# A change to a kernel

A Trainium2 kernel in Tile for eight cores. Each change is traced through the code before it is run; then its result is given, and at the end why.

## The inputs

From the reference program:

~~~python
D_MODEL = 1024
BATCH = 1
SEQ = 2048
DEPTH = 1
CHUNK = 64
MIX_WIDTH = D_MODEL
POOL_WIDTH = MIX_WIDTH // 2
POOL_WINDOWS = (2, 4, 8, 16)
POOL_GROUPS = len(POOL_WINDOWS)
POOL_GROUP_DIM = POOL_WIDTH // POOL_GROUPS
DN_WIDTH = MIX_WIDTH - POOL_WIDTH
DN_HEADS = 4
DN_HEAD_DIM = DN_WIDTH // DN_HEADS
CONV_K = 4
IN_COLS = POOL_WIDTH + 4 * DN_WIDTH + 2 * DN_HEADS
MEM_LEN = 256
XA_HEADS = 4
XA_HEAD_DIM = D_MODEL // XA_HEADS
D_FF = 4 * D_MODEL
EPS = 1e-6
kernel_name = "hymba_pool_gdn_memxattn_layer"
_drawn_inputs = setup_float32
def setup_float32(seed: int = 0) -> dict:
    key = jax.random.key(0)
    ks = jax.random.split(key, 24)
    def nrm(k, shape, scale):
        return jax.random.normal(k, shape, jnp.float32) * scale
    def gain(k, shape):
        return 1.0 + 0.05 * jax.random.normal(k, shape, jnp.float32)
    L = DEPTH
    return {
        "x": nrm(ks[0], (BATCH, SEQ, D_MODEL), 1.0),
        "mem": nrm(ks[1], (BATCH, MEM_LEN, D_MODEL), 1.0),
        "norm_mix_g": gain(ks[2], (L, D_MODEL)),
        "w_in": nrm(ks[3], (L, D_MODEL, IN_COLS), D_MODEL ** -0.5),
        "w_pool": nrm(ks[4], (L, POOL_GROUPS, POOL_GROUP_DIM, POOL_GROUP_DIM), POOL_GROUP_DIM ** -0.5),
        "pool_scale": gain(ks[5], (L, POOL_WIDTH)),
        "conv_w": nrm(ks[6], (L, CONV_K, 3 * DN_WIDTH), CONV_K ** -0.5),
        "a_log": jnp.log(jax.random.uniform(ks[7], (L, DN_HEADS), jnp.float32, 1.0, 16.0)),
        "dt_bias": 0.5 + 0.1 * jax.random.normal(ks[8], (L, DN_HEADS), jnp.float32),
        "dn_out_norm_g": gain(ks[9], (L, DN_HEAD_DIM)),
        "w_out": nrm(ks[10], (L, MIX_WIDTH, D_MODEL), MIX_WIDTH ** -0.5),
        "norm_xattn_g": gain(ks[11], (L, D_MODEL)),
        "mem_norm_g": gain(ks[12], (L, D_MODEL)),
        "w_xq": nrm(ks[13], (L, D_MODEL, D_MODEL), D_MODEL ** -0.5),
        "w_xk": nrm(ks[14], (L, D_MODEL, D_MODEL), D_MODEL ** -0.5),
        "w_xv": nrm(ks[15], (L, D_MODEL, D_MODEL), D_MODEL ** -0.5),
        "w_xo": nrm(ks[16], (L, D_MODEL, D_MODEL), D_MODEL ** -0.5),
        "norm_mlp_g": gain(ks[17], (L, D_MODEL)),
        "w_up": nrm(ks[18], (L, D_MODEL, D_FF), D_MODEL ** -0.5),
        "w_down": nrm(ks[19], (L, D_FF, D_MODEL), D_FF ** -0.5),
        "final_norm_g": gain(ks[20], (D_MODEL,)),
    }
def setup_float32(seed=0):
    import zlib
    import numpy as np
    out = dict(_drawn_inputs(seed))
    spreads = {}
    factors = {'dt_bias': 8.0,
     'dn_out_norm_g': 3.243,
     'norm_xattn_g': 8.0,
     'mem_norm_g': 8.0,
     'norm_mlp_g': 6.526}
    for name, (base, spread) in spreads.items():
        noise = np.random.default_rng([zlib.crc32(name.encode()), seed]).standard_normal(out[name].shape)
        drawn = base * np.exp(spread * noise) if base else spread * noise
        out[name] = __import__('jax').numpy.asarray(drawn.astype(out[name].dtype))
    for name, factor in factors.items():
        out[name] = (out[name] * factor).astype(out[name].dtype)
    return out
def setup_inputs():
    return {k: jnp.asarray(v).astype(jnp.bfloat16) for k, v in setup_float32(0).items()}
~~~

## The kernel

This version passes the check below. Parts that the changes do not touch are left out, as marked.

~~~python
import math
from collections import deque
from contextlib import ExitStack
import concourse.bass as bass
from concourse import mybir
from concourse.libnrt import PhysicalAddress, get_dma_mask_from_physical, logical_to_physical_core_id
AF = mybir.ActivationFunctionType
ALU = mybir.AluOpType
AX = mybir.AxisListType
BF = mybir.dt.bfloat16
F32 = mybir.dt.float32
HF = mybir.dt.float16
P = 128
NCORES = 8
ROWS = 256
HALO = 16
D = 1024
# ... lines 18 to 29 left out
def bc(ap, shape):
    while len(ap.shape) < len(shape):
        ap = ap.unsqueeze(len(ap.shape))
    return ap.to_broadcast(shape)
def mid(ap, n):
    a = ap.unsqueeze(1)
    return a.to_broadcast([a.shape[0], n, a.shape[2]])
# ... lines 37 to 39 left out
class Kernel:
    def __init__(self, tc, ins, outs, es):
        self.tc, self.nc, self.ins, self.out = tc, tc.nc, ins, outs[0]
        self.cp = es.enter_context(tc.sbuf_pool(name="const", bufs=1))
        self.wp = es.enter_context(tc.sbuf_pool(name="wts", bufs=6))
        self.keep = es.enter_context(tc.sbuf_pool(name="keep", bufs=1))
        self.np = es.enter_context(tc.sbuf_pool(name="norm", bufs=2))
        self.pp = es.enter_context(tc.psum_pool(name="ps", bufs=6))
        self.rr = 0
    def ps(self, shape, dtype=F32, tag="mm", bufs=None):
        return self.pp.tile(shape, dtype, tag=tag, name=tag, bufs=bufs or (6 if tag == "mm" else 2))
    def copy(self, out, in_, eng=None):
        if eng is None:
            self.rr ^= 1
            eng = "v" if self.rr else "s"
        if eng == "v":
            self.nc.vector.tensor_copy(out, in_)
        else:
            self.nc.scalar.copy(out, in_)
    def rstd_from(self, out, ss, scale, eps_tile, bias=0.0):
        n = ss.shape[0]
        t = self.np.tile([P, ss.shape[1]], F32, name="lnt", tag="lnt%d" % ss.shape[1])
        self.act(t[:n], ss, AF.Ln, bias=eps_tile[:n], scale=scale)
        self.act(out, t[:n], AF.Exp, scale=-0.5)
    def load_w(self, name, col0, ncols, k0=0, nk=8, pool=None, after=None):
        nc = self.nc
        w = (pool or self.wp).tile([P, nk, ncols], BF, tag="w", name="w")
        src = self.ins[name][0][k0 * P:(k0 + nk) * P, col0:col0 + ncols]
        ld = nc.sync.dma_start(w[:], src.rearrange("(k p) n -> p k n", p=P))
        if after is not None:
            self.tc.add_manual_dep(self.raw_inst(ld), after.name, mybir.DependencyInfo(
                mybir.DependencyClass.Sync, mybir.DependencyReason.DATA), reason="exchange first")
        return w
    def build(self):
# ... lines 74 to 85 left out
        with tc.sbuf_pool(name="late", bufs=1, reuse_waits="tile") as self.ap, \
                tc.sbuf_pool(name="lsmall", bufs=2, reuse_waits="tile") as self.sp, \
# ... lines 88 to 111 left out
        self.pid_s = nc.sync.partition_id()
        self.pid_v = nc.vector.partition_id()
    def bcast_load(self, name, n, pool=None, eng=None):
        t = (pool or self.cp).tile([P, n], BF, name="bc_" + name)
        src = self.ins[name]
        src = src[0:1, :] if len(src.shape) == 2 else src[:].unsqueeze(0)
        (eng or self.nc.gpsimd).dma_start(t[:], src.to_broadcast([P, n]))
        return t
    def load_inputs(self):
        nc, ins = self.nc, self.ins
        x = ins["x"]
        self.xt = self.ap.tile([P, 2, D], BF, name="xt")
        self.xh = self.ap.tile([HALO, D], BF, name="xh", tag="zs")
        self.cw = self.cp.tile([56, P], BF, name="cw")
# ... lines 126 to 153 stand in the diff
        nc, cp = self.nc, self.cp
        pool, vec = nc.gpsimd, nc.vector
        f = lambda name, shape, dt: cp.tile(shape, dt, name=name)
        self.eps = f("eps", [P, 1], F32)
# ... lines 158 to 168 left out
        vec.memset(negb[:], -1.0)
        self.oh = f("oh", [P, 8], F32)
        vec.tensor_copy(self.oh[:], tab[:, bass.ds(7 - self.pid_v, 8)])
# ... lines 172 to 177 stand in the diff
            pool.affine_select(out=t[:], in_=(src or self.onesb)[:], compare_op=op, fill=0.0,
                               base=base, pattern=pattern, channel_multiplier=mult)
            return t
        self.ident = select("ident", HF, ALU.is_equal, [[-1, P]], 0, 1)
        self.pw = cp.tile([P, HALO], F32, name="pw")
# ... lines 183 to 185 left out
        self.sl = select("sl", BF, ALU.is_gt, [[-1, P]], 0, 1)
# ... lines 187 to 197 left out
            self.level_mask(b)
        pt = self.ps([P, 56], HF, tag="tp")
# ... lines 200 to 205 stand in the diff
        pool.affine_select(out=self.m_inc[:], in_=self.onesb[:], compare_op=ALU.is_ge, fill=0.0,
                           base=0, pattern=[[1, P]], channel_multiplier=-1)
# ... lines 208 to 217 left out
    def make_diag(self, t, eng=None):
        for j in range(4):
            c = j * 12 + t
# ... lines 221 to 243 stand in the diff
        junk = self.np.tile([P, D], BF, name="junk", tag="junk" + eng, bufs=1)
        if eng == "s":
            nc.scalar.activation(junk[:n, :cols], src, AF.Square, accum_out=ss[:n])
        else:
# ... lines 248 to 310 stand in the diff
        for i in range(2):
            for k in range(8):
                nc.tensor.matmul(pb[:, i, :], lhsT=hT[:, k, HALO + i * P:HALO + (i + 1) * P], rhs=self.w_ba[:, k, :],
                                 start=(k == 0), stop=(k == 7))
        self.ba = self.ap.tile([P, 2, 8], F32, name="ba")
        nc.vector.tensor_copy(self.ba[:], pb[:])
    def fill(self, n=1):
        for _ in range(n):
            if self.pend:
                self.pend()
                self.pend = None
            if self.units:
                pe, self.pend = self.units.popleft()
                pe()
# ... lines 325 to 327 left out
    def unit(self, pe, ev=None):
        self.units.append((pe, ev))
    def proj_mm(self, w, h):
        pr = self.ps([P, HALO + ROWS])
        for k in range(8):
            self.nc.tensor.matmul(pr[:], lhsT=w[:, k, h * P:(h + 1) * P], rhs=self.hT[:, k, :],
                                  start=(k == 0), stop=(k == 7))
        return pr
# ... lines 336 to 348 left out
        raws, st = {}, {}
        def proj(h):
            def pe():
                if h % 2 == 0:
                    raws[h // 2] = self.raw_tile()
                st[h] = self.proj_mm(w, h)
            def ev():
                self.copy(raws[h // 2][:, h % 2, :], st[h][:], "s")
            return pe, ev
        def conv(hp):
            def pe():
                st["c", hp] = self.conv_mm(raws[hp], t0, hp)
            def ev():
                self.act(dst[:, hp * 2:hp * 2 + 2, :], st["c", hp][:], AF.Silu)
            return pe, ev
        return [proj(0), proj(1), proj(2), conv(0), proj(3), None, conv(1)]
    def z_units(self):
        nc, hT = self.nc, self.hT
        self.zs = self.ap.tile([P, 2, 512], HF, name="zs")
        st = {}
        def z(i):
            def pe():
                st[i] = self.ps([P, 512])
                for k in range(8):
                    nc.tensor.matmul(st[i][:], lhsT=hT[:, k, HALO + i * P:HALO + (i + 1) * P],
                                     rhs=self.w_z[:, k, :], start=(k == 0), stop=(k == 7))
            def ev():
                self.act(self.zs[:, i, :], st[i][:], AF.Silu)
            return pe, ev
        return [z(0), z(1)]
    def k_path(self):
# ... lines 380 to 386 stand in the diff
        kh = self.ap.tile([P, 4, ROWS], HF, name="h_k")
        raws = [self.raw_tile() for _ in range(2)]
# ... lines 389 to 394 left out
        def silu_k(hp, pc):
            sl = slice(hp * 2, hp * 2 + 2)
# ... lines 397 to 406 left out
        def norm_k(hp, sq):
            sl = slice(hp * 2, hp * 2 + 2)
# ... lines 409 to 415 left out
        p0 = self.proj_mm(self.w_k, 0)
        p1 = self.proj_mm(self.w_k, 1)
        ev_raw(0, p0)
# ... lines 419 to 425 stand in the diff
        self.act(ea[:], self.alog[:], AF.Exp)
        nc.scalar.activation(t3[:], t2[:], AF.Abs)
        self.act(t3[:], t3[:], AF.Exp, scale=-1.0)
# ... lines 429 to 437 left out
        for c in range(2):
            gt = sp.tile([P, 2, 4, P], BF, name="gt", tag="gt%d" % c, bufs=1)
# ... lines 440 to 443 left out
        for c in range(2):
            dtb = self.ap.tile([P, 4, P], HF, name="dtb%d" % c)
            nc.gpsimd.tensor_tensor(dtb[:], mid(self.m_str[:], 4), bc(beta[:, c, :], [P, 4, P]), ALU.mult)
# ... lines 447 to 460 stand in the diff
                nc.tensor.matmul(pg[:, m], lhsT=lt[:], rhs=ghl[:, s].rearrange("p c h -> p (c h)"),
                                 start=(s == 0), stop=(s == 1))
# ... lines 463 to 481 left out
        self.fill()
        norm_k(1, sq1)()
        for c in range(2):
# ... lines 485 to 490 stand in the diff
            for s in range(2):
# ... lines 492 to 496 left out
    def solve(self):
        nc, sp, apool = self.nc, self.sp, self.ap
        kh = self.hat["k"]
        C, H = (0, 1), range(4)
        cs = lambda c: slice(c * P, (c + 1) * P)
        LT, T, U, X = {}, {}, {}, {}
        self.act_set(SILU)
        for c in C:
# ... lines 505 to 512 left out
            nc.vector.tensor_tensor(U[c][:], mid(self.ident[:], 4), tmp[:], ALU.subtract)
        kd2 = apool.tile([P, 2, 4, P], HF, name="kd2", tag="c_k")
        vk2 = apool.tile([P, 2, 4, 2, P], HF, name="vk2", tag="mB")
# ... lines 516 to 521 stand in the diff
            T[c] = sp.tile([P, 4, P], HF, name="T", tag="T%d" % c, bufs=1)
            nc.scalar.copy(T[c][:], pt[:])
        kn = apool.tile([P, 2, 4, P], HF, name="kn", tag="uw2")
        vs = self.cs["v"]
        def kprep(c):
            pk = self.ps([P, 4, P], HF, tag="tp")
# ... lines 528 to 531 left out
            nc.gpsimd.tensor_tensor(self.kdec[c], kn[:, c], bc(self.eg[:, 1, c, :], [P, 4, P]), ALU.mult)
        def vprep(c):
            pv = self.ps([P, 4, P], HF, tag="tp")
# ... lines 535 to 545 stand in the diff
            comp = lambda t: t[:].rearrange("p h (m e) -> p (h m) e", e=b)
# ... lines 547 to 553 stand in the diff
                xo = X[c][:].rearrange("p h (m s e) -> p h m s e", s=2, e=b)[:, :, :, 0, :]
# ... lines 555 to 557 left out
            for c in C:
# ... lines 559 to 565 left out
                pu[c] = self.ps([P, 4, 64])
                nc.tensor.matmul(comp(pu[c]), lhsT=self.ident[:], rhs=half(U[c], 1), start=True, stop=False)
                for h in H:
# ... lines 569 to 587 stand in the diff
    def transitions(self):
        nc, sp, apool = self.nc, self.sp, self.ap
        kdec, vk, U, vs = self.kdec, self.vk, self.U, self.cs["v"]
        C, H = (0, 1), range(4)
        cs = lambda c: slice(c * P, (c + 1) * P)
        ei2 = self.ei2
        uw2 = apool.tile([P, 2, 4, 2, P], HF, name="uw2", tag="uw2")
        uw = self.uw = {c: uw2[:, c] for c in C}
        for c in C:
            for hp in range(2):
                pw = self.ps([P, 2, 2, P])
                for u in range(2):
                    h = hp * 2 + u
# ... lines 601 to 610 stand in the diff
        self.A0, self.B0 = A, B[0]
# ... lines 612 to 631 left out
        for pr in range(2):
            nc.scalar.copy(self.mine[:, pr, 0], p1[:, pr * 2:pr * 2 + 2, :])
            nc.vector.tensor_copy(self.mine[:, pr, 1], p2[:, pr * 2:pr * 2 + 2, :])
    def broadcast(self, every, mine):
        with self.tc.collective(replica_groups=GROUPS, shared_outs=[every], sems=1) as cc:
            (recv,) = cc.sems
            inc = cc.remote_dma_broadcast_einops(every, mine, remote_sem=recv, repeat="R p f -> S p R f")
            cc.wait_inc(recv, inc, acquire=[every])
    def exchange(self):
        nc, sp, apool, hT = self.nc, self.sp, self.ap, self.hT
        C, H = (0, 1), range(4)
        cs = lambda c: slice(c * P, (c + 1) * P)
# ... lines 644 to 654 stand in the diff
        pq = []
        for hp in range(2):
            s2 = cq[:, hp * 2:hp * 2 + 2, :]
# ... lines 658 to 662 left out
        for hp in range(2):
            ln = sp.tile([P, 2, ROWS], F32, name="lnq", tag="lnq", bufs=1)
            self.act(ln[:], pq[hp][:], AF.Ln, bias=self.eps[:])
# ... lines 666 to 690 stand in the diff
        while step < w:
            nx = sp.tile([P, W], F32, name="pw", tag="pw%d" % (g // 2))
            lo = 2 * step - 1
            e.tensor_tensor(nx[:, lo:W], src[:, lo:W], src[:, lo - step:W - step], ALU.add)
            src, step = nx, 2 * step
        u, pooled = self.pool_u[g], self.pooled
# ... lines 697 to 705 left out
    def attn(self, c):
        nc, H = self.nc, range(4)
        kh, qh = self.hat["k"], self.hat["q"]
        cs = slice(c * P, (c + 1) * P)
        pa = self.ps([P, 4, P])
        for h in H:
            nc.tensor.matmul(pa[:, h, :], lhsT=kh[:, h, cs], rhs=qh[:, h, cs], start=True, stop=True)
        self.attnT[c] = self.ap.tile([P, 4, P], HF, name="attnT%d" % c)
        nc.vector.tensor_tensor(self.attnT[c][:], pa[:], self.dt[c][:], ALU.mult)
    def out_map(self, c):
        nc, H = self.nc, range(4)
        p = self.ps([P, 4, P])
        for h in H:
            nc.tensor.matmul(p[:, h, :], lhsT=self.uw[c][:, h, 1, :], rhs=self.attnT[c][:, h, :], start=True, stop=True)
        self.qS[c] = self.sp.tile([P, 4, P], HF, name="qt%d" % c, tag="T%d" % c, bufs=1)
        nc.vector.tensor_tensor(self.qS[c][:], self.qg2[:, c], p[:], ALU.subtract)
    def out_map1(self):
        nc, H = self.nc, range(4)
        p = self.ps([P, 4, P])
        for h in H:
            nc.tensor.matmul(p[:, h, :], lhsT=self.A0[:, h, :], rhs=self.qS[1][:, h, :], start=True, stop=True)
        qa = self.sp.tile([P, 4, P], HF, name="qa1", tag="u1", bufs=1)
# ... lines 728 to 746 stand in the diff
        pk = self.ps([P, 256])
        for k in range(8):
            nc.tensor.matmul(pk[:], lhsT=self.w_xk[:, k, :], rhs=mT[:, k, :], start=(k == 0), stop=(k == 7))
        self.copy(mine[:, 0:256], pk[:], "s")
    def mem_v(self):
        nc, mT, mine = self.nc, self.mT, self.kvmine
        pv = self.ps([P, 2, P])
        for i in range(2):
            for k in range(8):
                nc.tensor.matmul(pv[:, i, :], lhsT=mT[:, k, i * P:(i + 1) * P], rhs=self.w_xv[:, k, :],
                                 start=(k == 0), stop=(k == 7))
        self.copy(mine[:, 256:512], pv[:].rearrange("p i d -> p (i d)"), "v")
        self.kv = self.keep.tile([P, 8, 512], HF, name="kvall")
        self.broadcast(self.kv[:], mine[:])
    def pool_out(self):
        nc = self.nc
        self.yT = self.keep.tile([P, 8, ROWS], HF, name="yT")
# ... lines 764 to 778 stand in the diff
        self.w_out = [self.load_w("w_out", j * 512, 512) for j in range(2)]
        self.hx = self.keep.tile([P, 2, D], F32, name="hx")
# ... lines 781 to 787 stand in the diff
            nc.tensor.matmul(pS[:], lhsT=self.ident[:], rhs=ab[pr][:, r, 1], start=True, stop=False)
            for u in range(2):
                nc.tensor.matmul(pS[:, u, :], lhsT=ab[pr][:, r, 0, u, :], rhs=S[r, pr][:, u, :],
                                 start=False, stop=(u == 1))
            t = sp.tile([P, 2, P], HF, name="S", tag="S%d" % pr, bufs=3)
            c = (nc.scalar.copy if pr else nc.vector.tensor_copy)(t[:], pS[:])
            if (r, pr) == (1, 1):
# ... lines 795 to 812 stand in the diff
            for pr in range(2):
                pick(r, pr)
            extra.popleft()()
# ... lines 816 to 823 stand in the diff
                nc.tensor.matmul(po[c][:, h, :], lhsT=self.attnT[c][:, h, :], rhs=self.uw[c][:, h, 0, :],
                                 start=True, stop=False)
                if c == 1:
                    nc.tensor.matmul(po[c][:, h, :], lhsT=self.qt1[:, h, :], rhs=self.B0[:, h, :],
                                     start=False, stop=False)
                nc.tensor.matmul(po[c][:, h, :], lhsT=self.qS[c][:, h, :], rhs=Sin[:, h, :], start=False, stop=True)
# ... lines 830 to 869 stand in the diff
        o = self.out[0].rearrange("(r i p) d -> i p r d", i=2, p=P)[i]
        pieces = list(zip(bounds, bounds[1:]))
        with tc.collective(replica_groups=GROUPS, shared_outs=[e[:] for e in every], sems=len(pieces) + 1) as cc:
            passed = cc.remote_sem_update_broadcast(cc.sems[-1]).ins.remote_sem_inc()
            for arm in tc.SwitchCoreId([ENG.Pool]):
# ... lines 875 to 880 left out
                for sem, e, (lo, hi) in zip(cc.sems, every, pieces):
                    if rank:
                        cc.remote_dma(e[:, rank - 1, :], y[(lo, hi)][:], remote_sem=sem, pid=pa.pnc,
# ... lines 884 to 887 left out
        for e, (lo, hi) in zip(every, pieces):
            nc.scalar.dma_start(o[:, 0, lo:hi], y[(lo, hi)][:])
            nc.sync.dma_start(o[:, 1:, lo:hi], e[:])
    def tail(self):
        nc, sp, apool = self.nc, self.sp, self.ap
# ... lines 893 to 902 left out
        pS, prn = {}, {}
# ... lines 904 to 910 left out
        def scores(i, hps=(0, 1)):
            if 0 in hps:
                pS[i] = (sp.tile([P, 4, 256], HF, name="pr", tag="pr"), sp.tile([P, 4], F32, name="sm", tag="sm"),
                         sp.tile([P, 4], F32, name="mx", tag="mx"))
            pr, sm, mx = pS[i]
            for hp in hps:
# ... lines 917 to 925 left out
                for u in range(2):
                    hh = hp * 2 + u
                    self.act(pr[:, hh, :], p[:, u, :], AF.Exp, scale=1.0 / 16.0, bias=mx[:, hh:hh + 1],
                             accum_out=sm[:, hh:hh + 1])
        def soft(i):
            pr, sm, _ = pS[i]
            rc = sp.tile([P, 4], F32, name="rc2", tag="rc2")
            nc.vector.reciprocal(rc[:], sm[:])
            prn[i] = sp.tile([P, 4, 256], HF, name="prn", tag="prn")
# ... lines 935 to 947 stand in the diff
                po = self.ps([P, 4, P])
# ... lines 949 to 1025 left out
class RowNorm:
    def __init__(self, kern, i):
        self.k, self.h = kern, kern.hx[:, i, :]
# ... lines 1029 to 1042 stand in the diff
        k, nc = self.k, self.k.nc
        s1 = k.np.tile([P, 1], F32, name="s1", tag="rs", bufs=8)
        rs = k.np.tile([P, 1], F32, name="rs", tag="rs", bufs=8)
# ... lines 1046 to 1048 left out
    def scale_cols(self, g, bounds):
        rs, y = self.rstd(), {}
        for lo, hi in zip(bounds, bounds[1:]):
# ... lines 1052 to 1055 left out
    def scale(self, g):
        k, nc = self.k, self.k.nc
        rs = self.rstd()
        self.hn = k.np.tile([P, D], HF, name="hn", tag="hn")
        for j in range(2):
            sl = slice(j * 512, (j + 1) * 512)
# ... lines 1062 to 1069 stand in the diff
~~~

## The check

Each version is built for the chip and then run in the instruction-level simulator with its race detector on. The run must end, and the outputs must be finite and agree with the reference within bounds. A version can fail by a data race, a semaphore race, a deadlock, NaN or inf, wrong values, a read of memory that it has not written, or a refusal by the build. The simulator fills memory that was never written with NaN and refuses most reads of bytes that still belong to an earlier tile. Tile gives a tile its slot at its first write; tiles of one tag take their slots in the order in which the code first writes them, while other ready work may be reordered; a deadlock over slots is found when the kernel is built.

## Change 1, to the kernel above

~~~diff
--- before.py
+++ after.py
@@ -126,28 +126,28 @@
         self.w_ba = self.cp.tile([P, 8, 8], BF, name="w_ba")
         nc.scalar.dma_start(self.cw[0:48, :], ins["conv_w"][0].rearrange("j (t p) -> (j t) p", p=P))
         nc.scalar.dma_start(self.cw[48:56, :], ins["norm_mix_g"][0].rearrange("(k p) -> k p", p=P))
+        hs = ((self.pid_s + 7) % 8) * ROWS + (ROWS - HALO)
+        nc.sync.dma_start(self.xh[:], x[0, bass.ds(hs, HALO), :])
         for i in range(2):
             nc.sync.dma_start(self.xt[:, i, :], x[0, bass.ds(self.pid_s * ROWS + i * P, P), :])
-        hs = ((self.pid_s + 7) % 8) * ROWS + (ROWS - HALO)
-        nc.sync.dma_start(self.xh[:], x[0, bass.ds(hs, HALO), :])
         nc.sync.dma_start(self.w_ba[:], ins["w_in"][0][:, 2560:2568].rearrange("(k p) n -> p k n", p=P))
         self.dtb = self.bcast_load("dt_bias", 4, eng=nc.sync)
         self.alog = self.bcast_load("a_log", 4, eng=nc.sync)
         self.w_k = self.load_w("w_in", 1024, 512)
+        self.gains = self.cp.tile([13, P], BF, name="gains")
+        nc.sync.dma_start(self.gains[0:8, :], ins["mem_norm_g"][0].rearrange("(g p) -> g p", p=P))
+        nc.sync.dma_start(self.gains[8:12, :], ins["pool_scale"][0].rearrange("(g p) -> g p", p=P))
+        nc.sync.dma_start(self.gains[12:13, :], ins["dn_out_norm_g"][0:1, :])
         self.w_v = self.load_w("w_in", 1536, 512)
         self.mem = self.ap.tile([P, 2, D], BF, name="mem", tag="mA")
         nc.sync.dma_start(self.mem[:], ins["mem"][0].rearrange("(i p) d -> p i d", p=P))
+        self.w_pl = self.load_w("w_in", 0, 512)
         self.w_q = self.load_w("w_in", 512, 512)
+        self.w_z = self.load_w("w_in", 2048, 512)
         self.w_xk = self.cp.tile([P, 8, P], BF, name="w_xk")
         self.w_xv = self.cp.tile([P, 8, P], BF, name="w_xv")
         nc.sync.dma_start(self.w_xk[:], ins["w_xk"][0].rearrange("(k p) n -> p k n", p=P))
         nc.sync.dma_start(self.w_xv[:], ins["w_xv"][0].rearrange("(k p) n -> p k n", p=P))
-        self.w_z = self.load_w("w_in", 2048, 512)
-        self.w_pl = self.load_w("w_in", 0, 512)
-        self.g_o = self.bcast_load("dn_out_norm_g", P, eng=nc.sync)
-        self.gains = self.cp.tile([12, P], BF, name="gains")
-        nc.sync.dma_start(self.gains[0:8, :], ins["mem_norm_g"][0].rearrange("(g p) -> g p", p=P))
-        nc.sync.dma_start(self.gains[8:12, :], ins["pool_scale"][0].rearrange("(g p) -> g p", p=P))
         self.w_pool = self.cp.tile([P, 4, P], BF, name="w_pool")
         nc.sync.dma_start(self.w_pool[:], ins["w_pool"][0].rearrange("g c d -> c g d"))
     def consts(self):
@@ -172,6 +172,7 @@
         self.notfirst = f("notfirst", [P, 1], F32)
         vec.tensor_scalar(self.notfirst[:], self.oh[:, 0:1], -1.0, 1.0, ALU.mult, ALU.add)
         cwh = f("cwh", [56, P], HF)
+        self.rc = f("rc", [P, HALO], F32)
         vec.tensor_copy(cwh[:], self.cw[:])
         def select(name, dt, op, pattern, base, mult, src=None):
             t = f(name, [P, P], dt)
@@ -200,6 +201,7 @@
         nc.tensor.transpose(pt[:], cwh[:], self.ident[:56, :56])
         self.cwT = f("cwT", [P, 56], F32)
         vec.tensor_copy(self.cwT[:], pt[:])
+        vec.reciprocal(self.rc[:], self.pw[:])
         self.diag = self.ap.tile([P, 8, 4, P], HF, name="diag", tag="big")
         self.diag_q = self.ap.tile([P, 4, 4, P], HF, name="diag_q")
         self.m_inc = cp.tile([P, P], HF, name="m_inc")
@@ -221,23 +223,24 @@
             (eng or self.nc.gpsimd).tensor_scalar(self.taps(t, j), self.ident[:], self.cwT[:, c:c + 1], None, ALU.mult)
     def late_consts(self):
         nc, cp = self.nc, self.cp
-        self.ohI = cp.tile([P, 8, P], HF, name="ohI")
-        for r in range(1, 8):
-            nc.vector.tensor_scalar(self.ohI[:, r, :], self.ident[:], self.oh[:, r:r + 1], None, ALU.mult)
         self.cnt = cp.tile([P, 4, HALO], F32, name="cnt")
-        rc = cp.tile([P, HALO], F32, name="rc")
-        nc.vector.reciprocal(rc[:], self.pw[:])
         for g, w in enumerate((2, 4, 8, 16)):
             t = cp.tile([P, HALO], F32, name="cn%d" % g)
-            nc.vector.tensor_scalar(t[:], rc[:], 1.0 / w, -1.0 / w, ALU.max, ALU.add)
-            nc.vector.tensor_scalar(self.cnt[:, g, :], t[:], self.oh[:, 0:1], 1.0 / w, ALU.mult, ALU.add)
-        gh = cp.tile([12, P], HF, name="gh")
+            nc.gpsimd.tensor_scalar(t[:], self.rc[:], 1.0 / w, -1.0 / w, ALU.max, ALU.add)
+            nc.gpsimd.tensor_scalar(self.cnt[:, g, :], t[:], self.oh[:, 0:1], 1.0 / w, ALU.mult, ALU.add)
+    def late_gains(self):
+        nc, cp = self.nc, self.cp
+        gh = cp.tile([13, P], HF, name="gh")
         nc.vector.tensor_copy(gh[:], self.gains[:])
-        pt = self.ps([P, 12], HF, tag="tp")
-        nc.tensor.transpose(pt[:], gh[:], self.ident[:12, :12])
-        gT = cp.tile([P, 12], F32, name="gT")
+        pt = self.ps([P, 13], HF, tag="tp")
+        nc.tensor.transpose(pt[:], gh[:], self.ident[:13, :13])
+        gT = cp.tile([P, 13], F32, name="gT")
         nc.vector.tensor_copy(gT[:], pt[:])
-        self.gmT, self.psT = gT[:, 0:8], gT[:, 8:12]
+        self.gmT, self.psT, self.goT = gT[:, 0:8], gT[:, 8:12], gT[:, 12:13]
+    def pick_consts(self):
+        self.ohI = self.cp.tile([P, 8, P], HF, name="ohI")
+        for r in range(1, 8):
+            self.nc.vector.tensor_scalar(self.ohI[:, r, :], self.ident[:], self.oh[:, r:r + 1], None, ALU.mult)
     def sumsq(self, src, n=P, eng="s", cols=D):
         nc = self.nc
         ss = self.np.tile([P, 1], F32, name="ss", tag="ss", bufs=6)
@@ -248,63 +251,49 @@
             nc.vector.tensor_tensor_reduce(out=junk[:n, :cols], in0=src, in1=src, scale=1.0, scalar=0.0,
                                            op0=ALU.mult, op1=ALU.add, accum_out=ss[:n])
         return ss
-    def norm_T(self, src, g, outT, n=P, extra=None):
-        nc = self.nc
-        ss = self.sumsq(src, n)
-        rs = self.np.tile([P, 1], F32, name="rs", tag="rs", bufs=8)
-        self.rstd_from(rs[:n], ss[:n], 1.0 / D, self.eps)
-        if extra is not None:
-            nc.vector.tensor_tensor(rs[:n], rs[:n], extra[:n], ALU.mult)
-        hn = self.np.tile([P, D], HF, name="hn", tag="hn")
-        nc.vector.scalar_tensor_tensor(hn[:n], src, rs[:n], g[:n], ALU.mult, ALU.mult)
-        pt = self.ps([P, 8, n], HF, tag="tp")
+    def transposes(self, src, n=P, cut=4):
+        pts = [self.ps([P, hi - lo, n], HF, tag="tp") for lo, hi in ((0, cut), (cut, 8))]
         for k in range(8):
-            nc.tensor.transpose(pt[:, k, :], hn[:n, k * P:(k + 1) * P], self.ident[:n, :n])
-        if n == P:
-            self.copy(outT[:, 0:4, :], pt[:, 0:4, :], "s")
-            self.copy(outT[:, 4:8, :], pt[:, 4:8, :], "v")
-        else:
-            self.copy(outT, pt[:], "v")
-    def transposes(self, src, n=P):
-        pt = self.ps([P, 8, n], HF, tag="tp")
-        for k in range(8):
-            self.nc.tensor.transpose(pt[:, k, :], src[:n, k * P:(k + 1) * P], self.ident[:n, :n])
-        return pt
+            out = pts[0][:, k, :] if k < cut else pts[1][:, k - cut, :]
+            self.nc.tensor.transpose(out, src[:n, k * P:(k + 1) * P], self.ident[:n, :n])
+        return pts
     def norm_in(self):
         nc, npool = self.nc, self.np
         self.hT = hT = self.ap.tile([P, 8, HALO + ROWS], HF, name="hT")
         x0, x1 = self.xt[:, 0, :], self.xt[:, 1, :]
         small = lambda: npool.tile([P, 1], F32, name="rs", tag="rs", bufs=8)
         warm = self.ps([P, 512])
-        for _ in range(16):
+        for _ in range(30):
             nc.tensor.matmul(warm[:, 0:P], lhsT=self.onesb[:], rhs=self.onesb[:], start=True, stop=True)
         rs = [small() for _ in range(3)]
+        ssh = self.sumsq(self.xh[:], HALO, eng="v")
         self.make_diag(4, nc.vector)
         ss0 = self.sumsq(x0)
-        ssh = self.sumsq(self.xh[:], HALO, eng="v")
         self.rstd_from(rs[0][:], ss0[:], 1.0 / D, self.eps)
         self.rstd_from(rs[2][:HALO], ssh[:HALO], 1.0 / D, self.eps)
         ss1 = self.sumsq(x1)
         self.rstd_from(rs[1][:], ss1[:], 1.0 / D, self.eps)
         hn = [npool.tile([P, D], HF, name="hn", tag="hn") for _ in range(2)]
-        hnh = npool.tile([HALO, D], HF, name="hnh", tag="hn")
+        hnh = self.ap.tile([HALO, D], HF, name="hnh", tag="c_q")
         rh = small()
         nc.vector.tensor_scalar(hn[0][:], x0, rs[0][:], None, ALU.mult)
         nc.vector.tensor_tensor(rh[:HALO], rs[2][:HALO], self.notfirst[:HALO], ALU.mult)
         nc.vector.tensor_scalar(hnh[:], self.xh[:], rh[:HALO], None, ALU.mult)
         gT = self.cwT[:, 48:56]
-        pt = self.transposes(hn[0])
-        self.gain_copy(hT[:, :, HALO:HALO + P], pt, gT)
-        pt = self.transposes(hnh, HALO)
+        pts = self.transposes(hn[0], cut=3)
+        self.gain_copy(hT[:, :, HALO:HALO + P], pts, gT)
         nc.vector.tensor_scalar(hn[1][:], x1, rs[1][:], None, ALU.mult)
-        nc.vector.tensor_tensor(hT[:, :, 0:HALO], pt[:], bc(gT, [P, 8, HALO]), ALU.mult)
-        pt = self.transposes(hn[1])
-        self.gain_copy(hT[:, :, HALO + P:], pt, gT)
-    def gain_copy(self, out, pt, gT):
+        ph = self.ps([P, 8, HALO], HF)
+        for k in range(8):
+            nc.tensor.transpose(ph[:, k, :], hnh[:, k * P:(k + 1) * P], self.ident[:HALO, :HALO])
+        pts = self.transposes(hn[1], cut=3)
+        nc.vector.tensor_tensor(hT[:, :, 0:HALO], ph[:], bc(gT, [P, 8, HALO]), ALU.mult)
+        self.gain_copy(hT[:, :, HALO + P:], pts, gT)
+    def gain_copy(self, out, pts, gT):
         nc = self.nc
         for k in range(3):
-            nc.scalar.activation(out[:, k, :], pt[:, k, :], AF.Copy, scale=gT[:, k:k + 1])
-        nc.vector.tensor_tensor(out[:, 3:8, :], pt[:, 3:8, :], bc(gT[:, 3:8], [P, 5, P]), ALU.mult)
+            nc.scalar.activation(out[:, k, :], pts[0][:, k, :], AF.Copy, scale=gT[:, k:k + 1])
+        nc.vector.tensor_tensor(out[:, 3:8, :], pts[1][:], bc(gT[:, 3:8], [P, 5, P]), ALU.mult)
     def proj_ba(self):
         nc, hT = self.nc, self.hT
         pb = self.ps([P, 2, 8])
@@ -380,7 +369,13 @@
         nc, sp = self.nc, self.sp
         for t_ in (6, 7):
             self.make_diag(t_)
+        self.X = {(li, c): sp.tile([P, 4, P], HF, name="X", tag="X%d%d" % (li, c), bufs=1)
+                  for li in range(6) for c in range(2)}
+        for x in self.X.values():
+            nc.gpsimd.memset(x[:], 0.0)
+        self.late_consts()
         self.make_diag(5, nc.vector)
+        self.mem_stats()
         self.units, self.pend = deque(), None
         self.cs, self.hat = {}, {}
         ck = self.ap.tile([P, 4, ROWS], HF, name="c_k")
@@ -419,7 +414,7 @@
         self.proj_ba()
         p2 = self.proj_mm(self.w_k, 2)
         self.copy(raws[0][:, 1, :], p1[:], "v")
-        self.proj_ba()
+        self.late_gains()
         b8, a8 = self.ba[:, :, 0:4], self.ba[:, :, 4:8]
         nc.vector.tensor_tensor(t2[:], a8, mid(self.dtb[:], 2), ALU.add)
         self.act(t1[:], b8, AF.Exp, scale=-1.0)
@@ -447,14 +442,15 @@
             self.DTb.append(dtb)
         for t_ in (10, 11, 0, 1):
             self.make_diag(t_)
-        vu, qu, zu = self.proj_units("v"), self.proj_units("q"), self.z_units()
-        order = [vu[0], vu[1], vu[2], vu[4], vu[3], vu[6], qu[0], qu[1], qu[2], qu[3], qu[4], zu[0], qu[6], zu[1]]
+        vu, qu, zu, pu = self.proj_units("v"), self.proj_units("q"), self.z_units(), self.pool_units()
+        order = [vu[0], vu[1], vu[2], vu[4], vu[3], vu[6], pu[0], pu[1], pu[2], pu[3],
+                 qu[0], qu[1], qu[2], qu[4], qu[3], qu[6], zu[0], zu[1]]
         self.units.extend(order)
         c0 = self.conv_mm(raws[0], 4, 0)
         ev_raw(2, p2)
         mul0 = silu_k(0, c0)
         p3 = self.proj_mm(self.w_k, 3)
-        self.copy(raws[1][:, 1, :], p3[:], "s")
+        self.copy(raws[1][:, 1, :], p3[:], "v")
         pg = self.ps([P, 3, 8])
         for m, lt in enumerate((self.ut, self.sl, self.onesb)):
             for s in range(2):
@@ -485,6 +481,7 @@
             nc.vector.tensor_tensor(self.DTb[c][:], self.dt[c][:], self.DTb[c][:], ALU.mult)
         self.fill()
         self.eg = self.ap.tile([P, 3, 2, 4], F32, name="eg")
+        self.mem_rstd()
         self.act(self.eg[:], pg[:].rearrange("p m (c h) -> p m c h", c=2), AF.Exp)
         for c in range(2):
             pe = self.ps([P, 4, P])
@@ -516,6 +513,7 @@
         self.kdec = {c: kd2[:, c] for c in C}
         self.vk = {c: vk2[:, c] for c in C}
         for c in C:
+            self.fill()
             pt = self.ps([P, 4, P], HF, tag="tp")
             for h in H:
                 nc.tensor.transpose(pt[:, h, :], U[c][:, h, :], self.ident[:])
@@ -535,11 +533,6 @@
             for h in H:
                 nc.tensor.transpose(pv[:, h, :], vs[:, h, cs(c)], self.ident[:])
             self.copy(self.vk[c][:, :, 0, :], pv[:], "sv"[c])
-        def zero_x(c):
-            t = sp.tile([P, 4, P], HF, name="X", tag="X%d" % c, bufs=2)
-            nc.gpsimd.memset(t[:], 0.0)
-            return t
-        Xn = {c: zero_x(c) for c in C}
         for li, b in enumerate(LEVELS):
             half = lambda t, s: t[:].rearrange("p h (m s e) -> p (h m) s e", s=2, e=b)[:, :, s, :]
             hh = lambda t, h, s: t[:, h, :].rearrange("p (m s e) -> p m s e", s=2, e=b)[:, :, s, :]
@@ -547,7 +540,7 @@
             m = 64 // b
             px, pt, pu = {}, {}, {}
             for c in C:
-                X[c] = Xn[c]
+                X[c] = self.X[li, c]
                 px[c] = self.ps([P, 4, 64])
                 for h in H:
                     nc.tensor.matmul(px[c][:, h, :], lhsT=LT[c][:, h, :], rhs=hh(T[c], h, 0), start=True, stop=True)
@@ -569,19 +562,17 @@
                     nc.tensor.matmul(pu[c][:, h, :], lhsT=X[c][:, h, :], rhs=hh(U[c], h, 1),
                                      start=False, stop=(h == 3))
                 self.copy(half(U[c], 1), comp(pu[c]), "vs"[c])
-            if b < 64:
-                Xn = {c: zero_x(c) for c in C}
             if li in (0, 1):
                 self.make_diag(2 + li, nc.vector)
             if li in (1, 2):
                 kprep(li - 1)
-            if li == 2:
-                ei2 = []
+            if li == 3:
+                self.ei2 = []
                 for c in C:
                     ei = apool.tile([P, 4, P], HF, name="ei%d" % c)
                     nc.gpsimd.tensor_tensor(ei[:], mid(self.ident[:], 4), bc(self.eg[:, 2, c, :], [P, 4, P]), ALU.mult)
-                    ei2.append(ei)
-                self.ei2 = ei2
+                    self.ei2.append(ei)
+                self.window(3, nc.gpsimd)
             if li in (3, 4):
                 vprep(li - 3)
         self.U = U
@@ -601,10 +592,11 @@
                     nc.tensor.matmul(pw[:, u], lhsT=U[c][:, h, :], rhs=vk[c][:, h], start=True, stop=True)
                 for u in range(2):
                     h = hp * 2 + u
-                    if u == 0:
+                    if hp == 0:
                         nc.scalar.activation(uw[c][:, h], pw[:, u], AF.Copy, scale=self.beta[:, c, h:h + 1])
                     else:
                         nc.vector.tensor_scalar(uw[c][:, h], pw[:, u], self.beta[:, c, h:h + 1], None, ALU.mult)
+            self.fill()
         A = apool.tile([P, 4, P], HF, name="A0")
         AT = [apool.tile([P, 4, P], HF, name="AT%d" % c) for c in C]
         B = [apool.tile([P, 4, P], HF, name="B%d" % c) for c in C]
@@ -644,11 +636,13 @@
         self.ab = apool.tile([P, 2, 8, 4 * P], HF, name="aball", tag="big")
         for pr in range(2):
             self.broadcast(self.ab[:, pr], self.mine[:, pr].rearrange("p a h d -> p (a h d)"))
-        self.mem_stats()
-        self.late_consts()
+        self.window(2, nc.gpsimd)
+        self.pick_consts()
+        for g in (1, 0):
+            self.window(g, nc.vector)
+        self.mem_scale()
         self.flush()
         self.act_set(EXPLN)
-        self.mem_scale()
         cq = self.cs["q"]
         qh = apool.tile([P, 4, ROWS], HF, name="h_q")
         self.hat["q"] = qh
@@ -666,25 +660,25 @@
             rb = sp.tile([P, 2, ROWS], HF, name="rb", tag="rb", bufs=1)
             self.act(rb[:], ln[:], AF.Exp, scale=-0.5, bias=self.nb[:])
             nc.vector.tensor_tensor(qh[:, hp * 2:hp * 2 + 2, :], cq[:, hp * 2:hp * 2 + 2, :], rb[:], ALU.mult)
-        self.pool_u = {}
-        for g in (3, 2, 1, 0):
-            p = self.proj_mm(self.w_pl, g)
-            u = sp.tile([P, HALO + ROWS], F32, name="pu", tag="gt%d" % g if g < 2 else "pu%d" % g, bufs=1)
-            self.copy(u[:], p[:], "s")
-            self.pool_u[g] = u
-        self.pooled = apool.tile([P, 4, ROWS], HF, name="pooled")
-        self.window(3, nc.vector)
-        for g in (2, 1, 0):
-            self.window(g, nc.gpsimd)
-        for i in range(2):
-            z = self.zs[:, i, :].rearrange("p (h d) -> p h d", h=4)
-            nc.gpsimd.tensor_tensor(z, z, mid(self.g_o[:], 4), ALU.mult)
         self.qg2 = apool.tile([P, 2, 4, P], HF, name="qg2", tag="c_q")
         for c in C:
             dti = self.dt[c]
             nc.vector.tensor_tensor(dti[:], dti[:], mid(self.m_inc[:], 4), ALU.mult)
             nc.vector.tensor_tensor(self.qg2[:, c], qh[:, :, cs(c)], self.egb[c][:], ALU.mult)
         self.attnT, self.qS = {}, {}
+    def pool_units(self):
+        self.pool_u = {}
+        self.pooled = self.ap.tile([P, 4, ROWS], HF, name="pooled")
+        st = {}
+        def unit(g):
+            def pe():
+                st[g] = self.proj_mm(self.w_pl, g)
+            def ev():
+                u = self.sp.tile([P, HALO + ROWS], F32, name="pu", tag="gt%d" % g if g < 2 else "pu%d" % g, bufs=1)
+                self.copy(u[:], st[g][:], "s")
+                self.pool_u[g] = u
+            return pe, ev
+        return [unit(g) for g in (3, 2, 1, 0)]
     def window(self, g, e):
         sp, W, w = self.sp, HALO + ROWS, 2 << g
         src, step = self.pool_u[g], 1
@@ -728,19 +722,26 @@
         nc.scalar.copy(qa[:], p[:])
         self.qt1, self.qS[1] = self.qS[1], qa
     def mem_stats(self):
-        self.mss = [self.sumsq(self.mem[:, i, :], eng="v") for i in range(2)]
+        nc = self.nc
+        self.mss = self.cp.tile([P, 2], F32, name="mss")
+        self.mrs = self.cp.tile([P, 2], F32, name="mrs")
+        for i in range(2):
+            junk = self.np.tile([P, D], BF, name="junk", tag="junkv", bufs=1)
+            src = self.mem[:, i, :]
+            nc.vector.tensor_tensor_reduce(out=junk[:], in0=src, in1=src, scale=1.0, scalar=0.0,
+                                           op0=ALU.mult, op1=ALU.add, accum_out=self.mss[:, i:i + 1])
+    def mem_rstd(self):
+        self.rstd_from(self.mrs[:], self.mss[:], 1.0 / D, self.eps)
     def mem_scale(self):
         self.mhn = []
         for i in range(2):
-            rs = self.np.tile([P, 1], F32, name="rs", tag="rs", bufs=8)
-            self.rstd_from(rs[:], self.mss[i][:], 1.0 / D, self.eps)
             t = self.np.tile([P, D], HF, name="hn", tag="hn")
-            self.nc.vector.tensor_scalar(t[:], self.mem[:, i, :], rs[:], None, ALU.mult)
+            self.nc.vector.tensor_scalar(t[:], self.mem[:, i, :], self.mrs[:, i:i + 1], None, ALU.mult)
             self.mhn.append(t)
     def mem_T(self, i):
         if i == 0:
-            self.mT = self.ap.tile([P, 8, ROWS], HF, name="mT", tag="mhn")
-        self.gain_copy(self.mT[:, :, i * P:(i + 1) * P], self.transposes(self.mhn[i]), self.gmT)
+            self.mT = self.ap.tile([P, 8, ROWS], HF, name="mT", tag="mA")
+        self.gain_copy(self.mT[:, :, i * P:(i + 1) * P], self.transposes(self.mhn[i], cut=3), self.gmT)
     def mem_k(self):
         nc, mT = self.nc, self.mT
         self.kvmine = mine = self.ap.tile([P, 512], HF, name="kvmine")
@@ -764,15 +765,17 @@
         for g in range(4):
             pm = self.ps([P, ROWS])
             nc.tensor.matmul(pm[:], lhsT=self.w_pool[:, g, :], rhs=self.pooled[:, g, :], start=True, stop=True)
-            nc.scalar.activation(self.yT[:, g, :], pm[:], AF.Copy, scale=self.psT[:, g:g + 1])
-    def wout_pool(self, i, j):
+            if g % 2:
+                nc.scalar.activation(self.yT[:, g, :], pm[:], AF.Copy, scale=self.psT[:, g:g + 1])
+            else:
+                nc.vector.tensor_scalar(self.yT[:, g, :], pm[:], self.psT[:, g:g + 1], None, ALU.mult)
+    def wout(self, i, j, half):
         nc = self.nc
-        ph = self.ps([P, 512])
-        for k in range(4):
-            nc.tensor.matmul(ph[:], lhsT=self.yT[:, k, i * P:(i + 1) * P], rhs=self.w_out[j][:, k, :],
-                             start=(k == 0), stop=(k == 3))
-        nc.vector.tensor_tensor(self.hx[:, i, j * 512:(j + 1) * 512], ph[:],
-                                self.xt[:, i, j * 512:(j + 1) * 512], ALU.add)
+        if half == 0:
+            self.wph[i, j] = self.ps([P, 512])
+        for k in range(half * 4, half * 4 + 4):
+            nc.tensor.matmul(self.wph[i, j][:], lhsT=self.yT[:, k, i * P:(i + 1) * P], rhs=self.w_out[j][:, k, :],
+                             start=(k == 0), stop=(k == 7))
     def scan(self):
         nc, sp = self.nc, self.sp
         C, H = (0, 1), range(4)
@@ -781,7 +784,8 @@
         self.g_xa = self.ap.tile([P, D], BF, name="g_xa", tag="hT")
         nc.sync.dma_start(self.g_xa[:], self.ins["norm_xattn_g"][0:1, :].to_broadcast([P, D]))
         ab = [self.ab[:, pr].rearrange("p r (a h d) -> p r a h d", a=2, h=2) for pr in range(2)]
-        pin = self.ps([P, 4, P])
+        pin = [self.ps([P, 2, P]) for _ in range(2)]
+        self.wph = {}
         S = {(1, pr): ab[pr][:, 0, 1] for pr in range(2)}
         def step(r, pr):
             pS = self.ps([P, 2, P])
@@ -795,18 +799,10 @@
                 self.scan_started = self.raw_inst(c)
             S[r + 1, pr] = t[:]
         def pick(r, pr):
-            if r == 1:
-                if pr == 0:
-                    nc.tensor.matmul(pin[:].rearrange("p (a h) d -> p a (h d)", a=2), lhsT=self.ohI[:, r, :],
-                                     rhs=self.ab[:, :, 0, 2 * P:4 * P], start=True, stop=False)
-                return
-            nc.tensor.matmul(pin[:, pr * 2:pr * 2 + 2, :], lhsT=self.ohI[:, r, :], rhs=S[r, pr],
-                             start=False, stop=(r == 7 and pr == 1))
-        self.mem_T(0)
-        self.mem_T(1)
-        extra = deque([self.mem_k, self.mem_v, lambda: (self.attn(0), self.attn(1)),
-                       lambda: (self.out_map(0), self.out_map(1)), self.out_map1, lambda: None, self.pool_out]
-                      + [lambda i=i, j=j: self.wout_pool(i, j) for i in range(2) for j in range(2)])
+            nc.tensor.matmul(pin[pr][:], lhsT=self.ohI[:, r, :], rhs=S[r, pr], start=(r == 1), stop=(r == 7))
+        extra = deque([self.pool_out, lambda: self.mem_T(0), lambda: (self.attn(0), self.attn(1)),
+                       lambda: (self.mem_T(1), self.out_map(0), self.out_map(1)), self.mem_k,
+                       lambda: (self.out_map1(), self.mem_v())])
         for r in range(1, 7):
             for pr in range(2):
                 step(r, pr)
@@ -816,8 +812,10 @@
         for pr in range(2):
             pick(7, pr)
         Sin = self.ap.tile([P, 4, P], HF, name="Sin")
-        nc.scalar.copy(Sin[:, 0:2], pin[:, 0:2])
-        nc.vector.tensor_copy(Sin[:, 2:4], pin[:, 2:4])
+        nc.vector.tensor_copy(Sin[:, 0:2], pin[0][:])
+        nc.scalar.copy(Sin[:, 2:4], pin[1][:])
+        self.wout(0, 0, 0)
+        self.wout(0, 1, 0)
         po = [self.ps([P, 4, P]) for c in C]
         for c in C:
             for h in H:
@@ -830,40 +828,29 @@
         so = [sp.tile([P, 4], F32, name="so", tag="so") for c in C]
         ro = [sp.tile([P, 4], F32, name="ro", tag="ro") for c in C]
         scr = [sp.tile([P, P], BF, name="scr", tag="scr%d" % c, bufs=1) for c in C]
+        self.wout(1, 0, 0)
+        self.wout(1, 1, 0)
         for h in H:
             nc.scalar.activation(scr[0][:], po[0][:, h, :], AF.Square, accum_out=so[0][:, h:h + 1])
         for h in H:
-            nc.scalar.activation(scr[1][:], po[1][:, h, :], AF.Square, accum_out=so[1][:, h:h + 1])
-            if h == 1:
-                self.rstd_from(ro[0][:], so[0][:], 1.0 / P, self.eps)
-        self.rstd_from(ro[1][:], so[1][:], 1.0 / P, self.eps)
-        extra.popleft()()
+            nc.vector.tensor_tensor_reduce(out=scr[1][:], in0=po[1][:, h, :], in1=po[1][:, h, :], scale=1.0, scalar=0.0,
+                                           op0=ALU.mult, op1=ALU.add, accum_out=so[1][:, h:h + 1])
+        for c in C:
+            self.rstd_from(ro[c][:], so[c][:], 1.0 / P, self.eps)
         self.norms = [RowNorm(self, i) for i in C]
-        ys = []
         for c in C:
             y = sp.tile([P, 4, P], HF, name="y", tag="raw", bufs=4)
             for h in H:
                 nc.vector.scalar_tensor_tensor(y[:, h, :], po[c][:, h, :], ro[c][:, h:h + 1],
                                                self.zs[:, c, h * P:(h + 1) * P], ALU.mult, ALU.mult)
-            if c == 0:
-                extra.popleft()()
-                extra.popleft()()
-            ys.append(y)
-        for c in C:
             pt = self.ps([P, 4, P], HF, tag="tp")
             for h in H:
-                nc.tensor.transpose(pt[:, h, :], ys[c][:, h, :], self.ident[:])
-            self.copy(self.yT[:, 4:8, c * P:(c + 1) * P], pt[:], "s")
-            if c == 0:
-                extra.popleft()()
-                extra.popleft()()
+                nc.tensor.transpose(pt[:, h, :], y[:, h, :], self.ident[:])
+            nc.scalar.activation(self.yT[:, 4:8, c * P:(c + 1) * P], pt[:], AF.Copy, scale=self.goT)
         for c in C:
             for j in range(2):
-                ph = self.ps([P, 512])
-                for k in range(4, 8):
-                    nc.tensor.matmul(ph[:], lhsT=self.yT[:, k, c * P:(c + 1) * P], rhs=self.w_out[j][:, k, :],
-                                     start=(k == 4), stop=(k == 7))
-                self.norms[c].add(j, ph)
+                self.wout(c, j, 1)
+                self.norms[c].add(j, self.wph[c, j], self.xt[:, c, :])
             self.norms[c].scale(self.g_xa)
     def to_root(self, i, y, every, bounds):
         nc, tc = self.nc, self.tc
@@ -935,13 +922,13 @@
             for hh in range(4):
                 nc.vector.tensor_scalar(prn[i][:, hh, :], pr[:, hh, :], rc[:, hh:hh + 1], None, ALU.mult)
         def probs_T(i):
-            pt = self.ps([P, 8, P], HF, tag="tp")
-            for hh in range(4):
-                for mm in range(2):
-                    nc.tensor.transpose(pt[:, hh * 2 + mm, :], prn[i][:, hh, mm * P:(mm + 1) * P], self.ident[:])
             pT = sp.tile([P, 8, P], HF, name="pT", tag="pT")
-            self.copy(pT[:, 0:4], pt[:, 0:4], "s")
-            self.copy(pT[:, 4:8], pt[:, 4:8], "v")
+            for s in range(2):
+                pt = self.ps([P, 4, P], HF, tag="tp")
+                for b in range(4):
+                    nc.tensor.transpose(pt[:, b, :], prn[i][:, s * 2 + b // 2, b % 2 * P:(b % 2 + 1) * P],
+                                        self.ident[:])
+                self.copy(pT[:, s * 4:s * 4 + 4], pt[:], "sv"[s])
             return pT
         def attend(i, pT):
             for m2 in range(2):
@@ -1029,14 +1016,14 @@
         self.ss = None
     def start(self, n):
         self.ss = self.k.np.tile([P, n], F32, name="ss%d" % n, tag="ss%d" % n, bufs=4)
-    def add(self, j, psum):
+    def add(self, j, psum, res=None):
         if j == 0:
             self.start(2)
-        self.add_cols(j, j * 512, (j + 1) * 512, psum)
-    def add_cols(self, j, lo, hi, psum):
+        self.add_cols(j, j * 512, (j + 1) * 512, psum, res)
+    def add_cols(self, j, lo, hi, psum, res=None):
         k, nc = self.k, self.k.nc
         sl = slice(lo, hi)
-        nc.vector.tensor_tensor(self.h[:, sl], psum[:], self.h[:, sl], ALU.add)
+        nc.vector.tensor_tensor(self.h[:, sl], psum[:], (self.h if res is None else res)[:, sl], ALU.add)
         junk = k.np.tile([P, D], BF, name="junk", tag="junks", bufs=1)
         nc.scalar.activation(junk[:, sl], self.h[:, sl], AF.Square, accum_out=self.ss[:, j:j + 1])
     def rstd(self):
@@ -1062,8 +1049,8 @@
             nc.vector.scalar_tensor_tensor(self.hn[:, sl], self.h[:, sl], rs[:], g[:, sl], ALU.mult, ALU.mult)
     def to(self, outT):
         k, nc = self.k, self.k.nc
-        pt = k.ps([P, 8, P], HF, tag="tp")
         for j in range(2):
-            for c in range(j * 4, j * 4 + 4):
-                nc.tensor.transpose(pt[:, c, :], self.hn[:, c * P:(c + 1) * P], k.ident[:])
-            k.copy(outT[:, j * 4:j * 4 + 4, :], pt[:, j * 4:j * 4 + 4, :], "sv"[j])
+            pt = k.ps([P, 4, P], HF, tag="tp")
+            for c in range(4):
+                nc.tensor.transpose(pt[:, c, :], self.hn[:, (j * 4 + c) * P:(j * 4 + c + 1) * P], k.ident[:])
+            k.copy(outT[:, j * 4:j * 4 + 4, :], pt[:], "sv"[j])
~~~

### Trace

1. The diff, hunk by hunk.
   - Loads: `xh` goes before `xt`, weights are reordered, `gains` grows to 13 rows with `dn_out_norm_g` in row 12, and `g_o` goes.
   - Constants: `rc` is computed in `consts`; `late_consts` moves to GpSimd; `late_gains` and `pick_consts` are split off.
   - `transposes` returns two "tp" tiles; `hnh` takes tag "c_q"; `ph` is an "mm" tile.
   - `k_path`: twelve X tiles are zeroed, and memory statistics and pool units come early.
   - `solve`, `transitions`: extra fills, pre-zeroed X, `ei2` and `window(3)` at `li == 3`.
   - `exchange`: windows 2, 1, 0 run before `flush`. `mT` takes tag "mA".
   - `scan`: `pin` becomes two tiles, `wph` four tiles held across halves, the output squares of c=1 go to VectorE, and the gain moves to `goT`.
   - Tail and `RowNorm`: transposes split into two tiles; `add` takes a residual.

2. Gains. Row 12 is written by `self.gains[12:13, :]`, and `gh`, `pt` and `gT` all have 13 rows or columns. The PE transpose writes 13 two-byte slots. The Trainium skill (PSUM page) says a last slot without a partner is paired with zero, so the half-word after column 12 becomes zero. That lies in the tile's padded bank and nobody reads it. `goT` is a [P,1] column indexed by head dimension, and in `yT[:, 4:8, ...]` the partition is the head dimension, so moving the gain from `zs` to this copy keeps the product.

3. `transposes` with `cut=3` makes tiles of [P,3,128] and [P,5,128] fp16: 768 and 1280 bytes, one bank each. `gain_copy` reads `pts[0][:, k, :]` for k=0..2 and `pts[1][:]` against `out[:, 3:8, :]`. Indices agree. Two "tp" slots serve each call, and the next call waits for the copies, which depend on nothing later. Tile `ph` has its own "mm" bank.

4. Do the reused tags fit? `hnh` is 1024 fp16 = 2048 bytes, as is `qg2` on "c_q". Its readers, the eight transposes, precede the q conv. `mT` is 8·256·2 = 4096 bytes, as is `mem` at 2·1024·2. The last reader of `mem` is `mem_scale` in `exchange`, ahead of `mem_T`. Any other "mA" tile would stand in left-out lines.

5. Is `pool_u[3]` present when `self.window(3, nc.gpsimd)` runs at `li == 3`? Units now start with six v units, then pools 3, 2, 1, 0. A unit's evacuation runs one fill after its matmul, so v's last conv finishes at fill 7, and pool 3 at fill 8. The earlier version calls `vprep(0)` at the same point and needs v complete, so at least 7 fills lie before it; the change adds two in `for c in C:` of `solve`, giving at least 9. Pool 0 finishes at fill 11, and `transitions` adds two more, so at least 11 precede windows 2, 1 and 0. Each key exists.

6. Can the "gt0" and "gt1" reuse by `pu` block `k_path`? Pool group 1 is evacuated at fill 10. `k_path` itself calls `fill` three times, so at most 3 fills lie before its last `gt` readers. The `gt` readers in `k_path` are therefore already issued. No cycle forms there.

7. X tiles. Keys cover `li` 0..5. The list LEVELS is left out; U starts as identity minus one masked term, and the old `if b < 64` marks 64 as last, which fits b=2,4,8,16,32,64, six levels. Each level writes only its `s=0` halves over a fully zeroed tile. Twelve tiles of 1024 bytes replace four; the growth of 8 KiB is partly offset by tag "mhn" (4 KiB) and `g_o`. A total cannot be formed from the lines in view.

8. Constants before use: `self.rc` is written after `pw` in `consts`; `cnt` is written by GpSimd in `late_consts`, called in `k_path`, before the first window. All operands are SBUF, legal on GpSimd. `mss` columns 0 and 1 are both written by accumulators before `mem_rstd`, which precedes `mem_scale`. `ohI` is made in `exchange` before `scan`.

9. `scan` queue and banks. The deque has six entries and r runs 1..6, one pop each, none later. Each `pin[pr]` is a bank of its own with `start=(r == 1)` and `stop=(r == 7)`, so no group clears another. After the `Sin` copies the live "mm" tiles are four `wph` and two `po`: exactly six. `wph(1,0)` needs the `pin` slots, released by those copies. `po` is released by the `y` products, and `wph` by `add`; nothing else asks for "mm" in between.

10. `wout`: half 0 runs k=0..3 with start at 0, half 1 k=4..7 with stop at 7. `yT[:, 0:4]` comes from `pool_out` at r=1. `add` writes `hx` from `wph` plus `xt`, one PSUM operand and one SBUF operand. That is sound.

11. Squares of the output. Formerly c=1 used `nc.scalar.activation(scr[1][:], po[1][:, h, :], AF.Square, accum_out=...)`, one PSUM input. Now: `nc.vector.tensor_tensor_reduce(out=scr[1][:], in0=po[1][:, h, :], in1=po[1][:, h, :], ...)`. `po` is made by `self.ps([P, 4, P])`, hence PSUM. Are two PSUM tensor inputs legal on VectorE? The Trainium skill (PSUM page) states that a VectorE instruction may take at most one tensor input from PSUM, and that given two, the second reads as zeros with no error. The exempt cases are pointer scalars and the match-value pairs; this is neither. The other uses of this instruction, in `sumsq` and `mem_stats`, have SBUF sources.

12. Following it: for h=0..3 each product is po·0 = 0, so `so[1]` is 0 in all four columns. `rstd_from(ro[c], so[c], 1/P, eps)` gives (1e-6)^-0.5 = 1000 if `eps` holds the reference EPS. `y` for c=1 is then po·1000·silu(z) rather than a normalised row. The second 128 rows of each core get a mixer term off by a large factor, in `yT[:, 4:8, 128:256]`, then `hx`. The values can stay finite in fp16 for moderate po. The first 128 rows use ScalarE and stay right.

13. Remaining places. `probs_T`: for s=0, b=0..3 the head is s*2+b//2 = 0,0,1,1 and the half 0,1,0,1, matching the former hh*2+mm order. `RowNorm.to` maps (j*4+c) likewise. Both are four fp16 blocks, 1024 bytes per bank.

14. Forecast: queue counts, slots and lifetimes close. The one certain fault is the double PSUM read, present on every schedule. By the cited rule it gives no error but zero sums, hence wrong values; a builder that enforces the rule would refuse the kernel instead, which is the second possibility. A simulator that ignores the rule would let it through.

Verdict before the run: it gives wrong values (chance of passing: 35 in 100).

### Result

The version was refused by the build.

~~~text
AssertionError: custom_op TENSOR_TENSOR_REDUCE: in0 and in1 are both PSUM; copy one to SBUF first
~~~

## Trying a fix

Step 11 found this fault: `in0` and `in1` of TENSOR_TENSOR_REDUCE are both `po[1][:, h, :]`, from `self.ps`. To keep these squares on VectorE, the repair must give it an SBUF source; a copy keeps the squares off ScalarE. Every other printed use has SBUF sources.

~~~diff
--- before.py
+++ after.py
@@ -829,4 +829,6 @@
         ro = [sp.tile([P, 4], F32, name="ro", tag="ro") for c in C]
         scr = [sp.tile([P, P], BF, name="scr", tag="scr%d" % c, bufs=1) for c in C]
+        oc = sp.tile([P, 4, P], HF, name="oc", tag="X00", bufs=1)
+        nc.vector.tensor_copy(oc[:], po[1][:])
         self.wout(1, 0, 0)
         self.wout(1, 1, 0)
@@ -834,5 +836,5 @@
             nc.scalar.activation(scr[0][:], po[0][:, h, :], AF.Square, accum_out=so[0][:, h:h + 1])
         for h in H:
-            nc.vector.tensor_tensor_reduce(out=scr[1][:], in0=po[1][:, h, :], in1=po[1][:, h, :], scale=1.0, scalar=0.0,
+            nc.vector.tensor_tensor_reduce(out=scr[1][:], in0=oc[:, h, :], in1=oc[:, h, :], scale=1.0, scalar=0.0,
                                            op0=ALU.mult, op1=ALU.add, accum_out=so[1][:, h:h + 1])
         for c in C:
~~~

The copy reads one PSUM tensor and each reduction reads only SBUF, so the refusal goes. Tile `oc` takes the slot of tag "X00", whose [P, 4, P] fp16 tile is last read in `solve`, so no space is added; fp16 rounding of the sums is slight. The assertion may have hidden an SBUF total raised by the twelve X tiles, or a slot cycle in the new order. Those rest on left-out lines and are the main risk. Chance of passing: 77 in 100.

The patched version passed the check.

The run confirms that the squares of c=1 can stay on VectorE once `oc` holds the values of `po[1]` in SBUF, and that the slots and space then suffice; the patched version was not run on a chip. The patch cures the fault and keeps the whole change. It adds one VectorE copy, and the inputs to that sum are now fp16 instead of fp32; it is these inputs that are rounded to fp16, not the sums. That no left-out line still needs tag "X00" was a guess.

## Why change 1 failed

What decides the case is the limit on the Trainium skill's PSUM page: a VectorE instruction takes at most one tensor input from PSUM. The builder enforces it for this reduction by where the two operands lie, so no schedule, slot count or value matters.

Before the change, the squares for c=1 ran as a ScalarE activation with a single PSUM input and `accum_out`, which the limit does not touch. A square written as a two-input product names its source twice, so moving it to VectorE turned one PSUM input into two. The existing reductions in `sumsq` were safe because their printed sources, such as `self.xh[:]`, lie in SBUF.

The page's zeros describe what hardware does with such an instruction. The check never reached that point: the assertion stopped the build before any value was computed.

On a chip. The build refuses this version, so no program exists and nothing reaches a chip.

The trace in hindsight. Step 11 found the right line and the right rule. Step 12 then took the skill page's sentence, that the second input reads as zeros with no error, as the outcome of the check, and worked out wrong values. Step 14 named a refusal only as the second possibility. What was assumed is that the builder does not enforce the limit. The check's list includes a refusal by the build, which comes before any value is computed.

Step 7's growth of 8 KiB per partition is right, but it states the offset from "mhn" without a condition. The diff removes the one printed use of that tag, so the offset holds only if no left-out line uses it. The trace claimed no second fault, and the patched version, which keeps the twelve X tiles, passed.

To carry over. A VectorE instruction may take at most one tensor input from PSUM; pointer scalars do not count, and the match-value pairs are exempt. When a change moves work on a PSUM tile to VectorE, check the memory of every tensor input, also where one tile is named twice. For the reduction here the build refuses two PSUM inputs.
